# A change to a kernel

A Trainium2 kernel in Tile. Each change is traced through the code before it is run; then its result is given, and at the end why.

## The inputs

From the reference program:

~~~python
D_MODEL = 1024
BATCH = 1
SEQ = 512
DEPTH = 1
MIX_WIDTH = D_MODEL
ATTN_WIDTH = MIX_WIDTH // 2
SSM_WIDTH = MIX_WIDTH - ATTN_WIDTH
HEAD_DIM = 64
N_HEADS = ATTN_WIDTH // HEAD_DIM
DILATED_BRANCHES = ((128, 1), (512, 4), (2048, 16))
BLOCK = 128
SSM_GROUP = 16
N_SSM_GROUPS = SSM_WIDTH // SSM_GROUP
STATE_DIM = 64
D_FF = 2816
IN_WIDTH = 3 * ATTN_WIDTH + SSM_WIDTH
NORM_EPS = 1e-6
DT_MIN = 1e-3
DT_MAX = 1e-1
kernel_name = "hybrid_dilated_alibi_attn_s5_macaron_layer"
_drawn_inputs = setup_inputs
def setup_inputs(seed: int = 0) -> dict:
    key = jax.random.key(seed)
    ks = jax.random.split(key, 24)
    f32 = jnp.float32
    L = DEPTH
    def nrm(k, shape, scale):
        return jax.random.normal(k, shape, f32) * scale
    def gain(k):
        return 1.0 + 0.05 * jax.random.normal(k, (L, D_MODEL), f32)
    n_idx = jnp.arange(STATE_DIM, dtype=f32)
    a_re = -0.5 + 0.01 * jax.random.normal(ks[9], (L, N_SSM_GROUPS, STATE_DIM), f32)
    a_im = math.pi * n_idx + 0.01 * jax.random.normal(ks[10], (L, N_SSM_GROUPS, STATE_DIM), f32)
    log_dt = jax.random.uniform(ks[11], (L, N_SSM_GROUPS), f32,
                                math.log(DT_MIN), math.log(DT_MAX))
    return {
        "x": jax.random.normal(ks[0], (BATCH, SEQ, D_MODEL), f32),
        "ffn1_pre_g": gain(ks[1]),
        "ffn1_w_in": nrm(ks[2], (L, D_MODEL, 2 * D_FF), D_MODEL ** -0.5),
        "ffn1_w_out": nrm(ks[3], (L, D_FF, D_MODEL), D_FF ** -0.5),
        "ffn1_post_g": gain(ks[4]),
        "mix_pre_g": gain(ks[5]),
        "w_mix_in": nrm(ks[6], (L, D_MODEL, IN_WIDTH), D_MODEL ** -0.5),
        "a_re": a_re,
        "a_im": a_im,
        "log_dt": log_dt,
        "b_re": nrm(ks[12], (L, N_SSM_GROUPS, STATE_DIM, SSM_GROUP), (2 * SSM_GROUP) ** -0.5),
        "b_im": nrm(ks[13], (L, N_SSM_GROUPS, STATE_DIM, SSM_GROUP), (2 * SSM_GROUP) ** -0.5),
        "c_re": nrm(ks[14], (L, N_SSM_GROUPS, SSM_GROUP, STATE_DIM), (2 * STATE_DIM) ** -0.5),
        "c_im": nrm(ks[15], (L, N_SSM_GROUPS, SSM_GROUP, STATE_DIM), (2 * STATE_DIM) ** -0.5),
        "d_skip": nrm(ks[16], (L, SSM_WIDTH), 1.0),
        "w_glu": nrm(ks[17], (L, SSM_WIDTH, SSM_WIDTH), SSM_WIDTH ** -0.5),
        "b_glu": nrm(ks[18], (L, SSM_WIDTH), 0.01),
        "w_mix_out": nrm(ks[19], (L, MIX_WIDTH, D_MODEL), MIX_WIDTH ** -0.5),
        "mix_post_g": gain(ks[20]),
        "ffn2_pre_g": gain(ks[21]),
        "ffn2_w_in": nrm(ks[22], (L, D_MODEL, 2 * D_FF), D_MODEL ** -0.5),
        "ffn2_w_out": nrm(ks[23], (L, D_FF, D_MODEL), D_FF ** -0.5),
        "ffn2_post_g": gain(ks[7]),
    }
def setup_inputs(seed=0):
    import zlib
    import numpy as np
    out = dict(_drawn_inputs(seed))
    spreads = {}
    factors = {'a_re': 64.0,
     'b_re': 2.797,
     'b_im': 2.776,
     'c_re': 2.782,
     'c_im': 2.766,
     'b_glu': 23.458,
     'ffn2_post_g': 3.628}
    for name, (base, spread) in spreads.items():
        noise = np.random.default_rng([zlib.crc32(name.encode()), seed]).standard_normal(out[name].shape)
        drawn = base * np.exp(spread * noise) if base else spread * noise
        out[name] = __import__('jax').numpy.asarray(drawn.astype(out[name].dtype))
    for name, factor in factors.items():
        out[name] = (out[name] * factor).astype(out[name].dtype)
    return out
~~~

## The kernel

This version passes the check below. Parts that the changes do not touch are left out, as marked.

~~~python
import math
from contextlib import ExitStack
import concourse.bass as bass
import concourse.tile as tile
from concourse import mybir
from concourse.masks import make_identity
F32 = mybir.dt.float32
F32R = mybir.dt.float32r
I32 = mybir.dt.int32
AF = mybir.ActivationFunctionType
ALU = mybir.AluOpType
AX = mybir.AxisListType
PSUM = bass.MemoryType.PSUM
DRAM = bass.MemoryType.DRAM
P = 128
S = 512
D = 1024
KD = D // P
FF = 2816
NF = FF // P
FMAIN = ((0, 7), (7, 7), (14, 4))
NT = 4
FLAST = ((0, 6), (6, 6), (12, 6))
QOFF = (0, 128, 384, 768, 1280)
RING = 8
HT = S // 2
H = 8
E = 64
NP = 16
T = 4
NCH = S // T
SC = 8
SI = NCH // SC
EPS = 1e-6
BIG = 1e30
class Layer:
    def __init__(self, ctx, tc, a):
        self.tc, self.nc, self.a = tc, tc.nc, a
        pool = lambda n, b, **k: ctx.enter_context(tc.tile_pool(name=n, bufs=b, **k))
        self.cst = pool("cst", 1)
        self.big = pool("big", 6)
        self.wp = pool("wp", 2)
        self.tp = pool("tp", 4)
# ... lines 44 to 47 left out
        self.ident = self.cst.tile([P, P], F32, name="ident")
        make_identity(nc, self.ident)
        self.ones = self.cst.tile([P, 2], F32, name="ones")
        nc.vector.memset(self.ones, 1.0)
        self.mhalf = self.cst.tile([P, 4], F32, name="mhalf")
        nc.scalar.activation(out=self.mhalf, in_=self.ones[:, :1].to_broadcast([P, 4]), func=AF.Copy, scale=-0.5)
        self.mone = self.cst.tile([P, 4], F32, name="mone")
        nc.vector.memset(self.mone, -1.0)
        self.sm = self.cst.tile([P, 52], F32, name="sm")
        self.gh = self.cst.tile([P, 52], F32, name="gh")
    def g(self, i, k, half=False):
        return (self.gh if half else self.sm)[:, 8 * i + k:8 * i + k + 1]
    def b16(self, name, dt=F32):
        return self.big.tile([P, KD, S], dt, name=name, tag="b16")
    def ktiles(self, name, dt=F32):
        t = self.b16(name, dt)
        f = lambda k: t[:, k]
        f.pair = lambda s: t[:, s]
        return f
    def bank(self, name):
        return self.ps.tile([P, S], F32, name=name, tag="bank")
    def tmp(self, name, dt=F32):
        return self.tp.tile([P, S], dt, name=name, tag="tmp")
    def wtiles(self, n, into=None):
        raw = self.wp.tile([P, 1024], F32, name="wraw", tag="wraw", bufs=3)
        if into is None:
            into = [self.wp.tile([P, 1024], F32R, name=t, tag=t, bufs=4) for t in ("whi", "wlo")]
        return [t[:, :n] for t in (raw, *into)]
    def wsplit(self, raw, hi, lo, pool=False, fix=lambda i: i):
        fix(self.nc.scalar.copy(out=hi, in_=raw))
        eng = self.nc.gpsimd if pool else self.nc.vector
        fix(eng.tensor_tensor(out=lo, in0=raw, in1=hi.bitcast(F32), op=ALU.subtract))
    def load(self, src, shape, into=None, pool=False):
        raw, hi, lo = self.wtiles(shape[0] * shape[1], into)
        self.nc.sync.dma_start(out=raw, in_=src)
        self.wsplit(raw, hi, lo, pool)
        v = lambda t: t.rearrange("p (k m) -> p k m", m=shape[1])
        return v(hi), v(lo)
    def tail_weights(self, pool):
        self.tw = [pool.tile([P, KD * NT * P], F32R, name="tw", tag=f"tw{i}", bufs=1) for i in range(2)]
    def load_tail(self, src, c, pool):
        sl = slice(c * 2 * NT * P, (c + 1) * 2 * NT * P)
        self.load(src[c], (2 * NT, P), [t[:, sl] for t in self.tw], pool)
    def fix(self, i):
        return self.tc.keep_in_program_order(i)
    def dma(self, **k):
        return self.fix(self.nc.sync.dma_start(**k))
    def mm(self, *a, fixed=True, **k):
        i = self.nc.tensor.matmul(*a, **k)
        if fixed:
            self.fix(i)
    def mm3(self, out, lh, ll, rh, rl, first, last, fixed=True):
        self.mm(out, lhsT=lh, rhs=rh, start=first, stop=False, fixed=fixed)
        self.mm(out, lhsT=lh, rhs=rl, start=False, stop=False, fixed=fixed)
        self.mm(out, lhsT=ll, rhs=rh, start=False, stop=last, fixed=fixed)
    def mmk(self, o, w, xh, xl, fixed=True, hooks={}):
        for k in range(KD):
            self.mm3(o, w[0][:, k], w[1][:, k], xh(k), xl(k), k == 0, k == KD - 1, fixed)
            if k in hooks:
                hooks[k]()
    def split(self, hi, lo, src, scale=None, fix=lambda i: i):
        nc = self.nc
        if scale is None:
            nc.scalar.copy(out=hi, in_=src)
            nc.vector.tensor_tensor(out=lo, in0=src, in1=hi.bitcast(F32), op=ALU.subtract)
        else:
            fix(nc.scalar.activation(out=hi, in_=src, func=AF.Copy, scale=scale))
            fix(nc.vector.scalar_tensor_tensor(out=lo, in0=src, scalar=scale, in1=hi.bitcast(F32),
                                               op0=ALU.mult, op1=ALU.subtract))
    def sq_acc(self, acc, src, first, eng=None, fix=lambda i: i):
        nc = self.nc
        t = acc
        if not first:
            t = self.tmp("sq")[:, :src.shape[-1]]
        fix(nc.scalar.activation(out=t, in_=src, func=AF.Square))
        if not first:
            i = (eng or nc.vector).tensor_tensor(out=acc, in0=acc, in1=t, op=ALU.add)
            if eng is nc.gpsimd:
                self.fix(i)
    def fold(self, acc, eng, fix):
        fix(eng.tensor_tensor(out=acc[:, :HT], in0=acc[:, :HT], in1=acc[:, HT:], op=ALU.add))
    def rstd(self, acc, y4, r, h0=0, h1=4, folded=False):
# ... lines 130 to 132 left out
        def sums(more=(), fix=lambda i: i, fixp=None):
# ... lines 134 to 141 left out
            v = self.sp.tile([P, 4], F32, name="nv", tag="nv")[:, :n]
# ... lines 143 to 145 left out
        def spread(fix=lambda i: i):
            rp = self.bank("rp")
            for b in range(n):
                self.mm(rp[:, b * P:(b + 1) * P], lhsT=y[:, b:b + 1].to_broadcast([P, P]),
                        rhs=self.ident, start=True, stop=True)
            if r is not None:
                fix(nc.scalar.copy(out=r[:, h0 * P:h1 * P], in_=rp[:, :n * P]))
            return rp[:, :n * P]
        return sums, spread
    def rtiles(self):
        return (self.cst.tile([P, 4], F32, name="r4", tag="r4", bufs=2),
                self.cst.tile([P, S], F32, name="rs", tag="rstd", bufs=2))
    def acct(self):
        return self.cst.tile([P, S], F32, name="acc", tag="acc", bufs=3)
# ... lines 160 to 163 left out
        self.xh, self.xl = self.ktiles("xh", F32R), self.ktiles("xl", F32R)
# ... lines 165 to 206 left out
        r4, r = self.rtiles()
        return o, r4, r, self.rstd(acc, r4, r)
    def boundary(self, y, tail, ipost, half, inext, chunks):
        nc = self.nc
        w = [self.load(c, (KD, P), pool=i % 2 == 1) for i, c in enumerate(chunks)]
        tw = [t.rearrange("p (m k j) -> p m k j", k=NT, j=P) for t in self.tw]
        hs = [slice(0, HT), slice(HT, S)]
        xh, xl = self.ktiles("xh", F32R), self.ktiles("xl", F32R)
        acc2 = self.acct()
        n4, nr = self.rtiles()
        o = [self.bank("first") for _ in w]
        p4 = self.sp.tile([P, 4], F32, name="p4", tag="p4")
        bank, acc = [None], [self.acct(), self.acct()]
# ... lines 220 to 222 left out
        def product(h, m):
            if m % 2 == 0 or m == 7:
                bank[0] = self.bank("yt").rearrange("p (m t) -> p m t", m=2)
            b = bank[0][:, m % 2 if m < 6 else 0]
            for k in range(NT):
                th, tl = tail(k)
                self.mm3(b, tw[0][:, m, k], tw[1][:, m, k], th[:, hs[h]], tl[:, hs[h]], k == 0, k == NT - 1)
            return bank[0]
        def gather(h, m, n, b, fix=lambda i: i):
            ym = y.pair(slice(m, m + n))[:, :, hs[h]]
            fix(nc.vector.tensor_tensor(out=ym, in0=b[:, :n], in1=ym, op=ALU.add))
        def squares(h, m, n, eng, fix=lambda i: i):
            m2 = slice(m % 2, m % 2 + n)
            t = (acc[h] if m == 0 else self.tmp("sq")).rearrange("p (m t) -> p m t", m=2)[:, m2]
            fix(nc.scalar.activation(out=t, in_=y.pair(slice(m, m + n))[:, :, hs[h]], func=AF.Square))
            if m and eng:
                ac = acc[h].rearrange("p (m t) -> p m t", m=2)[:, m2]
                (fix if eng is V else fx)(eng.tensor_tensor(out=ac, in0=ac, in1=t, op=ALU.add))
            return t.rearrange("p m t -> p (m t)")
        def prep(h, k, fix=lambda i: i):
            t = y(k)[:, hs[h]]
            xk = self.x(k)[:, hs[h]]
            fix(nc.vector.scalar_tensor_tensor(out=t, in0=t, scalar=self.g(ipost, k, half), in1=rr[h],
                                               op0=ALU.mult, op1=ALU.mult))
            fix(nc.vector.tensor_tensor(out=xk, in0=t, in1=xk, op=ALU.add))
            self.split(xh(k)[:, hs[h]], xl(k)[:, hs[h]], xk, self.g(inext, k), fix)
            self.sq_acc(acc2[:, hs[h]], xk, k == 0, nc.gpsimd)
        def begin(h, k, only=None):
            for i in range(len(w)) if only is None else (only,):
                self.mm3(o[i][:, hs[h]], w[i][0][:, k], w[i][1][:, k], xh(k)[:, hs[h]], xl(k)[:, hs[h]],
                         k == 0, k == KD - 1)
        V, G, fx = nc.vector, nc.gpsimd, self.fix
        b2 = [self.bank("yt")[:, :HT] for _ in range(2)]
        for ks in (range(NT - 1), (NT - 1,)):
            for m in range(2):
                for k in ks:
                    th, tl = tail(k)
                    self.mm3(b2[m], tw[0][:, m, k], tw[1][:, m, k], th[:, hs[0]], tl[:, hs[0]], k == 0, k == NT - 1)
        for m in range(2):
            gather(0, m, 1, b2[m].unsqueeze(1))
        squares(0, 0, 2, V)
# ... lines 264 to 305 left out
        self.xh, self.xl = xh, xl
        return o, n4, nr, pre[1]
    def ffn_chunks(self, w_in):
        return [w_in[c] for c in (0, NF, 1, NF + 1)]
    def ffn(self, n, first, scope, params):
        nc = self.nc
        last = not params
        w_in, w_out, w_tail = (self.a[n + t] for t in "iot")
        early = scope.enter_context(ExitStack())
        hook = self.tokens_first(scope) if last else self.ssm_params(early)
        o0, _, r, late = first
# ... lines 317 to 328 left out
        def products(f):
            o[f] = []
            for i, c in enumerate((f, NF + f)):
                w = self.ahead.pop(0) if self.ahead else self.load(w_in[c], (KD, P), pool=i == 1)
                b = self.bank("gu")
                self.mmk(b, w, self.xh, self.xl, hooks=between.get((f, i), other[i]))
                o[f].append(b)
        def hidden(f):
            gt, ut = self.tmp("gt"), self.tmp("ut")
            nc.vector.tensor_tensor(out=gt, in0=o[f][0], in1=r, op=ALU.mult)
            nc.scalar.activation(out=gt, in_=gt, func=AF.Silu)
            nc.vector.tensor_tensor(out=ut, in0=o[f][1], in1=r, op=ALU.mult)
            nc.vector.tensor_tensor(out=ut, in0=ut, in1=gt, op=ALU.mult)
            self.split(ah(f % RING), al(f % RING), ut)
        def outp(i):
            f0, nf = FMAIN[i]
            for m in range(KD):
                wh, wl = self.load(w_out[m][:, f0:f0 + nf, :].rearrange("p k m -> p (k m)"), (nf, P), pool=m % 2 == 1)
                b = self.bank("yo")
                for k in range(nf):
                    s = (f0 + k) % RING
                    self.mm3(b, wh[:, k], wl[:, k], ah(s), al(s), k == 0, k == nf - 1)
                if i == 0:
                    nc.scalar.copy(out=y(m), in_=b)
                else:
                    nc.vector.tensor_tensor(out=y(m), in0=b, in1=y(m), op=ALU.add)
# ... lines 355 to 370 left out
        for f in range(NF):
# ... lines 372 to 387 left out
            if f == NF - NT:
                for _ in hook:
                    pass
                early.close()
                self.tail_weights(scope.enter_context(self.tc.tile_pool(name="bd" + n, bufs=1)))
            if f >= NF - NT:
                self.load_tail(w_tail, f - (NF - NT), f % 2 == 1)
        tail = lambda k: (ah((NF - NT + k) % RING), al((NF - NT + k) % RING))
        if last:
            return self.finish(y, tail)
        outp(2)
        return y, tail
    def tokens_first(self, scope):
        nc = self.nc
        pool = scope.enter_context(self.tc.tile_pool(name="fin", bufs=1))
        xt = self.ktiles("xt")
        self.xt = lambda b, d: xt(2 * b + d)
        self.gt = pool.tile([P, 2, S], F32, name="gt")
# ... lines 406 to 412 left out
                nc.scalar.copy(out=self.xt(b, d), in_=o)
    def finish(self, y, tail):
        nc, V, fx = self.nc, self.nc.vector, self.fix
        tw = [t.rearrange("p (k d c) -> p k d c", k=NT, d=2) for t in self.tw]
        sums = self.sp.tile([P, 4, 2], F32, name="sums", tag="sums")
        rs = self.sp.tile([P, 4], F32, name="rs", tag="rs")
        o, yg = {}, {}
        def product(b, d, k0=0, k1=NT):
            if k0 == 0:
                o[b, d] = self.bank("yt")
            ts = slice(b * P, (b + 1) * P)
            for k in range(k0, k1):
                th, tl = tail(k)
                self.mm3(o[b, d], th[:, ts], tl[:, ts], tw[0][:, k, d], tw[1][:, k, d], k == 0, k == NT - 1)
        def gather(b, d):
            fx(V.tensor_tensor(out=y(b, d), in0=o[b, d], in1=y(b, d), op=ALU.add))
            fx(nc.scalar.activation(out=self.tmp("sq"), in_=y(b, d), func=AF.Square, accum_out=sums[:, b, d:d + 1]))
        def gain(b, d):
            yg[b, d] = self.wp.tile([P, S], F32, name="yg", tag="whi", bufs=4)
            fx(V.tensor_tensor(out=yg[b, d], in0=y(b, d), in1=self.gt[:, d], op=ALU.mult))
        def half_sum(b):
            fx(V.tensor_scalar(out=sums[:, b, :1], in0=sums[:, b, :1], scalar1=4.0 / D, scalar2=4.0 * EPS,
                               op0=ALU.mult, op1=ALU.add))
        def scale(b):
            fx(V.scalar_tensor_tensor(out=sums[:, b, :1], in0=sums[:, b, 1:], scalar=4.0 / D, in1=sums[:, b, :1],
                                      op0=ALU.mult, op1=ALU.add))
            fx(nc.gpsimd.tensor_tensor(out=rs[:, b:b + 1], in0=sums[:, b, :1], in1=self.mhalf[:, :1], op=ALU.pow))
        def final(b, d):
            fx(V.scalar_tensor_tensor(out=yg[b, d], in0=yg[b, d], scalar=rs[:, b:b + 1], in1=self.xt(b, d),
                                      op0=ALU.mult, op1=ALU.add))
            fx((nc.scalar if d else nc.sync).dma_start(
                out=self.a["out"][b * P:(b + 1) * P, d * S:(d + 1) * S], in_=yg[b, d]))
        early = [(b, d) for b in range(2) for d in range(2)]
        for b, d in early:
            product(b, d, 0, NT - 1)
        for b, d in early:
            product(b, d, NT - 1)
        for b in range(2, 4):
            for d in range(2):
                product(b, d)
        for b in range(4):
            gather(b, 0)
            gain(b, 0)
            half_sum(b)
            if b:
                final(b - 1, 0)
                final(b - 1, 1)
            gather(b, 1)
            gain(b, 1)
            scale(b)
        for d in range(2):
            final(3, d)
    def ssm_params(self, scope):
        nc, a = self.nc, self.a
        pool, pp = (scope.enter_context(self.tc.tile_pool(name=n, bufs=b)) for n, b in (("prb", 2), ("prm", 1)))
        cnt = [0]
        def new(shape=(NP,), dt=F32, tag=None, bufs=1):
            cnt[0] += 1
            n = tag or f"pp{cnt[0]}"
            return pp.tile([P] + list(shape), dt, name=f"pp{cnt[0]}", tag=n, bufs=bufs)
        V = nc.vector
        tt = lambda o, x, y, op: V.tensor_tensor(out=o, in0=x, in1=y, op=op)
        ts = lambda o, x, s1, s2, o0, o1: V.tensor_scalar(out=o, in0=x, scalar1=s1, scalar2=s2, op0=o0, op1=o1)
        stt = lambda o, x, s, y, o0, o1: V.scalar_tensor_tensor(out=o, in0=x, scalar=s, in1=y, op0=o0, op1=o1)
        MUL, ADD, SUB = ALU.mult, ALU.add, ALU.subtract
        MAGIC = 12582912.0
        ldt, ap, bt, ct = new(), new((2, NP)), new((2, NP, 16)), new((2, NP, 16))
# ... lines 480 to 483 left out
        self.dma(out=dsk[96:P], in_=a["d_skip"])
        self.dma(out=ap, in_=a["a_par"])
        self.dma(out=bt, in_=a["b_par"])
        self.dma(out=ct, in_=a["c_par"])
        def nearest(o, x, scale):
            ts(o, x, scale, MAGIC, MUL, ADD)
            V.tensor_scalar_add(o, o, -MAGIC)
# ... lines 491 to 533 left out
        dt, _ = exp(ldt)
        yield
        al, th = new(), new()
# ... lines 537 to 562 left out
        self.pw = self.cst.tile([P, 2, NP, SI], F32, name="pw")
# ... lines 564 to 590 left out
        gb = [pool.tile([P, NP, T, 2, 16], F32, name="gb", tag="b8") for _ in range(2)]
        for q in range(2):
            nc.gpsimd.memset(gb[q], 0.0)
        G = None
        for j in range(T - 1, -1, -1):
            H = tuple(new((NP, 16), tag=f"G{q}", bufs=2) for q in range(2))
            cmul(H, G or (bt[:, 0], bt[:, 1]), ab[1] if G else f, bc=bc16)
            G = H
# ... lines 599 to 605 left out
        self.w1d = self.dr.tile([P, 2, NP, P], F32, name="w1d")
        self.w2d = self.dr.tile([P, 2, NP, P], F32, name="w2d")
        self.kd = self.dr.tile([32, NP, T, 32], F32, name="kd")
# ... lines 609 to 628 left out
        kb = self.bank("kb")
        for n4 in range(4):
# ... lines 631 to 637 left out
        nc.scalar.copy(out=kt, in_=kb)
        yield
        kc = self.bank("kc")
        for n4 in range(4):
# ... lines 642 to 646 left out
        z = [pool.tile([P, NP, T, 2, 16], F32, name="zb", tag="b8") for _ in range(2)]
# ... lines 648 to 661 left out
    def attn_scores(self, ap, hp, qT, kT):
        nc = self.nc
        order = (3, 0, 2, 1)
        place = []
        for _ in range(2):
            b = [self.bank("sc") for _ in range(3)]
            place.append([b[0][:, 384:], b[1][:, :256], b[0][:, :384], b[2]])
        for t in order:
            for i in range(2):
                rows = slice(i * E, i * E + E)
                self.mm(place[i][t], lhsT=qT[rows, t * P:(t + 1) * P], rhs=kT[rows, :(t + 1) * P], start=True, stop=True)
        out = []
        for i in range(2):
            bias = ap.tile([P, S], F32, name="bias", tag="bias", bufs=2)
            nc.sync.dma_start(out=bias, in_=self.a["bias"][2 * hp + i])
            sc = ap.tile([P, 1280], F32, name="sc", tag="sc", bufs=2)
            nm, den, rd = (ap.tile([P, 4], F32, name=n, tag=n, bufs=2) for n in ("nm", "den", "rd"))
            for t in order:
                so = sc[:, QOFF[t]:QOFF[t + 1]]
                nc.vector.tensor_tensor_reduce(out=so, in0=place[i][t], in1=bias[:, 384 - t * P:], scale=1.0,
                                               scalar=3e38, op0=ALU.add, op1=ALU.min, accum_out=nm[:, t:t + 1])
                nc.scalar.activation(out=so, in_=so, func=AF.Exp, bias=nm[:, t:t + 1], scale=-1.0,
                                     accum_out=den[:, t:t + 1])
            if hp < 2:
                nc.vector.reciprocal(out=rd, in_=den)
            else:
                nc.gpsimd.tensor_tensor(out=rd, in0=den, in1=self.mone, op=ALU.pow)
            for t in range(4):
                so = sc[:, QOFF[t]:QOFF[t + 1]]
                if hp < 2:
                    nc.vector.tensor_scalar_mul(so, so, rd[:, t:t + 1])
                else:
                    nc.scalar.activation(out=so, in_=so, func=AF.Copy, scale=rd[:, t:t + 1])
            out.append(sc)
        return out
    def attn_turn(self, ap, sc):
        nc = self.nc
        b = [self.bank("pt") for _ in range(3)]
        pt = ap.tile([P, 1280], F32, name="ptt", tag="ptt", bufs=2)
        place = (0, 512, 1024, 896)
        for kb in (0, 1, 3, 2):
            for t in range(kb, 4):
                i, o = divmod(place[kb] + (t - kb) * P, S)
                c = QOFF[t] + kb * P
                self.fix(nc.tensor.transpose(b[i][:, o:o + P], sc[:, c:c + P], self.ident))
        for i, n in enumerate((512, 512, 256)):
            nc.scalar.copy(out=pt[:, i * S:i * S + n], in_=b[i][:, :n])
        return [pt[:, place[kb]:place[kb] + (4 - kb) * P] for kb in range(4)]
    def attn_values(self, po, pt, vn):
        for kb in range(4):
            for i in range(2):
                self.mm(po[i * E:i * E + E, kb * P:], lhsT=vn[:, kb, i * E:i * E + E], rhs=pt[i][kb],
                        start=kb == 0, stop=kb == 3)
    def mix_chunks(self):
        return [self.a["wmi"][c] for c in range(12, 16)]
    def mix(self, first, scope):
        early = scope.enter_context(ExitStack())
        ap = early.enter_context(self.tc.tile_pool(name="att", bufs=2))
        nc, a, tc = self.nc, self.a, self.tc
        dr = self.dr
        xh, xl = self.xh, self.xl
        o0, r4, r, late = first
        ud = dr.tile([4, P, T, NCH], F32, name="ud")
        def proj(c, hooks={}, w=None):
            w = w or self.load(a["wmi"][c], (KD, P))
            o = self.bank("prj")
            for k in range(KD):
                self.mm3(o, w[0][:, k], w[1][:, k], xh(k), xl(k), k == 0, k == KD - 1)
                if k in hooks:
                    hooks[k]()
                if k == 3 and not hooks:
                    yield
            t = pr[c] = ap.tile([P, S], F32, name="qkvT"[c // 4] + "T", tag="qk", bufs=5)
            if c < 4:
                self.fix(nc.vector.scalar_tensor_tensor(out=t, in0=o, scalar=-0.125, in1=r, op0=ALU.mult, op1=ALU.mult))
            else:
                self.fix(nc.vector.tensor_tensor(out=t, in0=o, in1=r, op=ALU.mult))
            yield
        pr = {}
        um = self.b16("um").rearrange("p (a n) (b c) -> p a (n b) c", a=2, c=P)
        U, M = um[:, 0], um[:, 1]
        self.fix(nc.gpsimd.memset(M, 0.0))
# ... lines 744 to 746 left out
        for _ in proj(0, {3: late[0], 7: late[1]}):
# ... lines 748 to 759 left out
            nc.scalar.dma_start(out=w1[:, c], in_=self.w1d[:, c])
        for _ in proj(4, w=w4):
            pass
        def turn_v(hp):
            o = self.bank("vt")
            for b in range(4):
                self.fix(nc.tensor.transpose(o[:, b * P:(b + 1) * P], pr[8 + hp][:, b * P:(b + 1) * P], self.ident))
            vn[hp] = ap.tile([P, 4, P], F32, name="vn", tag="vn", bufs=2)
            nc.scalar.copy(out=vn[hp].rearrange("p b c -> p (b c)"), in_=o)
        Hs = self.b16("Hs").rearrange("p (q n) (b k) -> p q (n b) k", q=2, k=NCH)
        ends = ap.tile([P, 2, NP, SC], F32, name="ends", tag="ends", bufs=1)
        def states(n4):
            for c in range(2):
                b = self.bank("st")
                for n in range(4):
                    self.mm(b[:, n * NCH:(n + 1) * NCH], lhsT=w1[:, c, n4 + n], rhs=U[:, n4 + n], start=True, stop=True)
                b = b.rearrange("p (n k) -> p n k", k=NCH)
                nc.scalar.copy(out=Hs[:, c, n4:n4 + 4, SC:], in_=b[:, :, :NCH - SC])
                nc.scalar.copy(out=ends[:, c, n4:n4 + 4], in_=b[:, :, NCH - SC:])
        def outputs(n4):
            w2 = self.wp.tile([P, 2, 4, P], F32, name="w2", tag="wraw", bufs=3)
            nc.sync.dma_start(out=w2, in_=self.w2d[:, :, 4 * n4:4 * n4 + 4])
            b = self.bank("ys")
            for t in range(T):
                ct = slice(t * 32, (t + 1) * 32)
                for q in (None, 0, 1):
                    for n in range(4):
                        i = 4 * n4 + n
                        o = b[n * 32:(n + 1) * 32, t * NCH:(t + 1) * NCH]
                        if q is None:
                            self.mm(o, lhsT=M[:, i, ct], rhs=U[:, i], start=True, stop=False)
                        else:
                            self.mm(o, lhsT=w2[:, q, n, ct], rhs=Hs[:, q, i], start=False, stop=q == 1)
            t, z = self.tmp("ge"), zg[:, n4]
            nc.scalar.activation(out=t, in_=b, func=AF.Square)
            nc.vector.scalar_tensor_tensor(out=t, in0=t, scalar=1.0 / 0.044715, in1=b, op0=ALU.add, op1=ALU.mult)
            nc.scalar.activation(out=t, in_=t, func=AF.Tanh, scale=0.044715 * math.sqrt(2.0 / math.pi))
            nc.vector.scalar_tensor_tensor(out=z, in0=t, scalar=1.0, in1=b, op0=ALU.add, op1=ALU.mult)
            self.split(zt[:, n4], zt[:, 4 + n4], z)
            nc.scalar.mul(z, z, 0.25)
        mo = {}
        def out_attn(m, ks=range(4)):
            if m not in mo:
                mo[m] = self.bank("mo"), self.load(a["wmoa"][m], (4, P))
            o, (wh, wl) = mo[m]
            for k in ks:
                self.mm3(o, wh[:, k], wl[:, k], cat[:, k], cat[:, 4 + k], k == 0, k == 3)
            if 3 in ks:
                nc.scalar.copy(out=y(m), in_=o)
        def pieces():
            for c in (1, 5, 8, 2, 6, 9, 3, 7, 10, 11):
                yield from proj(c)
        fill = pieces()
        f = lambda n=1: [next(fill, None) for _ in range(n)]
        vn = {}
        scores = lambda hp: self.attn_scores(ap, hp, pr[hp], pr[4 + hp])
        turn = lambda sc: self.attn_turn(ap, sc)
        def values(hp, pt):
            po = self.bank("pv")
            self.attn_values(po, pt, vn[hp])
            self.split(cat[:, hp], cat[:, 4 + hp], po)
        f()
        sc = scores(0)
        f(3)
        pt = [turn(sc[0])]
        f()
        pt.append(turn(sc[1]))
        f()
        sc = scores(1)
        states(0)
        states(4)
        turn_v(0)
        states(8)
        states(12)
        cat = self.b16("cat", F32R)
        scan = self.scan(ap, Hs, ends)
        def go(n=1):
            for _ in range(n):
                next(scan, None)
        def fg(n=1):
            for _ in range(n):
                f()
                go()
        values(0, pt)
        go(2)
        pt = [turn(sc[0])]
        fg()
        pt.append(turn(sc[1]))
        fg(5)
        for hp in (2, 3):
            sc = scores(hp)
            fg()
            turn_v(hp - 1)
            fg()
            values(hp - 1, pt)
            if hp == 2:
                go()
                pt = [turn(sc[0])]
                fg()
                pt.append(turn(sc[1]))
                fg(3)
        go(7)
        pt = [turn(sc[0]), turn(sc[1])]
        y = self.ktiles("ymix")
        out_attn(0, range(3))
        go()
        turn_v(3)
        out_attn(1, range(3))
        values(3, pt)
        go()
        out_attn(2, range(3))
        early.close()
        bdm = scope.enter_context(self.tc.tile_pool(name="bdm", bufs=1))
        self.tail_weights(bdm)
        zg = bdm.tile([P, 4, S], F32, name="zg")
        zt = self.b16("zz", F32R)
        tail = lambda c: self.load_tail(a["wmot"], c, False)
        for m in range(3):
            out_attn(m, (3,))
        go()
        out_attn(3)
        for n4 in range(4):
            outputs(n4)
            if n4 < 3:
                if n4 == 0:
                    go()
                out_attn(4 + n4)
                tail(n4)
        st = self.b16("so", F32R)
        so = [st[:, :4], st[:, 4:]]
        wg = [[v[:, 4 * m:4 * m + 4] for v in w] for w in (self.load(a["wgl"][m2], (8, P)) for m2 in range(2))
              for m in range(2)]
        og = {}
        def glu(m, ks=range(4)):
            if m not in og:
                og[m] = self.bank("gl")
            for k in ks:
                self.mm3(og[m], wg[m][0][:, k], wg[m][1][:, k], zt[:, k], zt[:, 4 + k], k == 0, k == 3)
            if 3 in ks:
                t = self.tmp("gt")
                nc.scalar.activation(out=t, in_=og[m], func=AF.Tanh, scale=0.25, bias=self.gh[:, 48 + m:49 + m])
                t2 = self.tmp("go")
                nc.vector.scalar_tensor_tensor(out=t2, in0=t, scalar=1.0, in1=zg[:, m], op0=ALU.add, op1=ALU.mult)
                v = lambda w: w.rearrange("p (s i j) -> p j i s", j=T, s=SC)
                self.split(v(so[0][:, m]), v(so[1][:, m]), t2.rearrange("p (j i s) -> p j i s", j=T, s=SC))
        for m in range(2):
            glu(m, range(3))
        for m in range(2):
            glu(m, (3,))
        glu(2)
        tail(3)
        glu(3)
        out_attn(7)
        return y, lambda i: (so[0][:, i], so[1][:, i])
    def scan(self, ap, Hs, ends):
        V = self.nc.vector
        tt = lambda o, x, y, op: self.fix(V.tensor_tensor(out=o, in0=x, in1=y, op=op))
        MUL, ADD, SUB = ALU.mult, ALU.add, ALU.subtract
        nb = 4
        h = Hs.rearrange("p q n (i s) -> p q n i s", s=SC)
        pw = self.pw
        def tmp(shape):
            t = ap.tile([P, nb * (SI - 1) * SC], F32, name="sx", tag="scan", bufs=3)
            n = math.prod(shape)
            names = " ".join("abcd"[:len(shape)])
            return t[:, :n].rearrange(f"p ({names}) -> p {names}", **dict(zip("abcd", shape)))
        def step(dst, src, pr, pi, shape):
            full = [2] + shape
            both = lambda v: v.unsqueeze(1).to_broadcast([P] + full)
            t1, t2 = tmp(full), tmp(full)
            tt(t1, both(pr), src, MUL)
            tt(t2, both(pi), src, MUL)
            tt(dst, dst, t1, ADD)
            tt(dst[:, 0], dst[:, 0], t2[:, 1], SUB)
            tt(dst[:, 1], dst[:, 1], t2[:, 0], ADD)
        b1 = lambda v: v.unsqueeze(2).to_broadcast([P, NP, SC])
        for i in range(1, SI):
            step(ends if i == SI - 1 else h[:, :, :, i + 1], h[:, :, :, i], b1(pw[:, 0, :, 0]), b1(pw[:, 1, :, 0]),
                 [NP, SC])
            yield
        self.fix(V.memset(h[:, :, :, 0, :1], 0.0))
        self.fix(V.tensor_copy(out=h[:, :, :, 0, 1:], in_=ends[:, :, :, :SC - 1]))
        yield
        for s in range(2, SC):
            step(h[:, :, :, 0, s], h[:, :, :, 0, s - 1], pw[:, 0, :, SI - 1], pw[:, 1, :, SI - 1], [NP])
            yield
        for n in range(0, NP, nb):
            nn = slice(n, n + nb)
            shape = [nb, SI - 1, SC]
            c = h[:, :, nn, 0]
            bp = lambda q: pw[:, q, nn, :SI - 1].unsqueeze(3).to_broadcast([P] + shape)
            bc = lambda q: c[:, q].unsqueeze(2).to_broadcast([P] + shape)
            d = h[:, :, nn, 1:]
            for q in range(2):
                t1, t2 = tmp(shape), tmp(shape)
                tt(t1, bp(0), bc(q), MUL)
                tt(t2, bp(1), bc(1 - q), MUL)
                tt(d[:, q], d[:, q], t1, ADD)
                tt(d[:, q], d[:, q], t2, SUB if q == 0 else ADD)
            yield
    def run(self, parts="fmg"):
        a = self.a
        nxt = {"f": (0, self.ffn_chunks(a["w1i"])), "m": (2, self.mix_chunks()), "g": (4, self.ffn_chunks(a["w2i"]))}
        post = {"f": (1, True), "m": (3, False)}
        ipre, chunks = nxt[parts[0]]
        first = self.start(chunks, ipre)
        for p, q in zip(parts, parts[1:] + " "):
            with ExitStack() as scope:
                if p == "m":
                    out = self.mix(first, scope)
                else:
                    out = self.ffn("w1" if p == "f" else "w2", first, scope, p == "f")
                if p != "g":
                    first = self.boundary(*out, *post[p], *nxt[q])
_SHAPES_OUT = (S, D)
def pack(i):
# ... lines 976 to 979 left out
    def two(w):
        return c(w[:, :, :-NT]), c(w[:, :, -NT:].reshape(4, 2, P, NT, P).transpose(0, 2, 1, 3, 4)).reshape(4, P, -1)
# ... lines 982 to 993 left out
    o["smalls"] = c(np.concatenate([o["smalls"], o["w1i"][0, :, :P]], 1))
    wm = i["w_mix_in"][0]
    o["wmi"] = mt(wm).reshape(16, P, D)
    wo, o["wmot"] = two(mt(i["w_mix_out"][0]))
    o["wmoa"] = wo.reshape(KD, P, 4 * P)
    o["wgl"] = c(mt(i["w_glu"][0]).reshape(2, 2, P, 4 * P).transpose(0, 2, 1, 3)).reshape(2, P, 8 * P)
    st = lambda v: v.reshape(NP, 2, E, *v.shape[2:]).swapaxes(0, 1)
    gp = lambda v: np.moveaxis(st(v), 2, 1).reshape(P, NP, *v.shape[2:])
# ... lines 1002 to 1014 left out
def kernel(**inputs):
# ... lines 1016 to 1020 left out
    aps = {n: nc.dram_tensor(n, v.shape, mybir.dt.from_np(v.dtype), kind="ExternalInput").ap()
           for n, v in arrays.items()}
    aps["out"] = nc.dram_tensor("out", _SHAPES_OUT, F32, kind="ExternalOutput").ap()
# ... lines 1024 to 1029 left out
~~~

## The check

Each version is built for the chip and then run in the instruction-level simulator with its race detector on. The run must end, and the outputs must be finite and agree with the reference within bounds. A version can fail by a data race, a semaphore race, a deadlock, NaN or inf, wrong values, a read of memory that it has not written, or a refusal by the build. The simulator fills memory that was never written with NaN and refuses most reads of bytes that still belong to an earlier tile. Tile gives a tile its slot at its first write; tiles of one tag take their slots in the order in which the code first writes them, while other ready work may be reordered; a deadlock over slots is found when the kernel is built.

## Change 1, to the kernel above

~~~diff
--- before.py
+++ after.py
@@ -83,11 +83,11 @@
         self.wsplit(raw, hi, lo, pool)
         v = lambda t: t.rearrange("p (k m) -> p k m", m=shape[1])
         return v(hi), v(lo)
-    def tail_weights(self, pool):
-        self.tw = [pool.tile([P, KD * NT * P], F32R, name="tw", tag=f"tw{i}", bufs=1) for i in range(2)]
-    def load_tail(self, src, c, pool):
-        sl = slice(c * 2 * NT * P, (c + 1) * 2 * NT * P)
-        self.load(src[c], (2 * NT, P), [t[:, sl] for t in self.tw], pool)
+    def load_tail(self, tp, src, c, pool):
+        if c == 0:
+            self.tw = []
+        self.tw.append([tp.tile([P, 2 * NT * P], F32R, name="tw", tag=f"tw{c}{i}", bufs=1) for i in range(2)])
+        self.load(src[c], (2 * NT, P), self.tw[c], pool)
     def fix(self, i):
         return self.tc.keep_in_program_order(i)
     def dma(self, **k):
@@ -209,7 +209,7 @@
     def boundary(self, y, tail, ipost, half, inext, chunks):
         nc = self.nc
         w = [self.load(c, (KD, P), pool=i % 2 == 1) for i, c in enumerate(chunks)]
-        tw = [t.rearrange("p (m k j) -> p m k j", k=NT, j=P) for t in self.tw]
+        tw = lambda i, m, k: self.tw[m // 2][i].rearrange("p (m k j) -> p m k j", k=NT, j=P)[:, m % 2, k]
         hs = [slice(0, HT), slice(HT, S)]
         xh, xl = self.ktiles("xh", F32R), self.ktiles("xl", F32R)
         acc2 = self.acct()
@@ -226,7 +226,7 @@
             b = bank[0][:, m % 2 if m < 6 else 0]
             for k in range(NT):
                 th, tl = tail(k)
-                self.mm3(b, tw[0][:, m, k], tw[1][:, m, k], th[:, hs[h]], tl[:, hs[h]], k == 0, k == NT - 1)
+                self.mm3(b, tw(0, m, k), tw(1, m, k), th[:, hs[h]], tl[:, hs[h]], k == 0, k == NT - 1)
             return bank[0]
         def gather(h, m, n, b, fix=lambda i: i):
             ym = y.pair(slice(m, m + n))[:, :, hs[h]]
@@ -257,7 +257,7 @@
             for m in range(2):
                 for k in ks:
                     th, tl = tail(k)
-                    self.mm3(b2[m], tw[0][:, m, k], tw[1][:, m, k], th[:, hs[0]], tl[:, hs[0]], k == 0, k == NT - 1)
+                    self.mm3(b2[m], tw(0, m, k), tw(1, m, k), th[:, hs[0]], tl[:, hs[0]], k == 0, k == NT - 1)
         for m in range(2):
             gather(0, m, 1, b2[m].unsqueeze(1))
         squares(0, 0, 2, V)
@@ -389,9 +389,9 @@
                 for _ in hook:
                     pass
                 early.close()
-                self.tail_weights(scope.enter_context(self.tc.tile_pool(name="bd" + n, bufs=1)))
+                tp = scope.enter_context(self.tc.tile_pool(name="bd" + n, bufs=1))
             if f >= NF - NT:
-                self.load_tail(w_tail, f - (NF - NT), f % 2 == 1)
+                self.load_tail(tp, w_tail, f - (NF - NT), f % 2 == 1)
         tail = lambda k: (ah((NF - NT + k) % RING), al((NF - NT + k) % RING))
         if last:
             return self.finish(y, tail)
@@ -413,7 +413,7 @@
                 nc.scalar.copy(out=self.xt(b, d), in_=o)
     def finish(self, y, tail):
         nc, V, fx = self.nc, self.nc.vector, self.fix
-        tw = [t.rearrange("p (k d c) -> p k d c", k=NT, d=2) for t in self.tw]
+        tw = lambda i, k, d: self.tw[k][i][:, d * S:(d + 1) * S]
         sums = self.sp.tile([P, 4, 2], F32, name="sums", tag="sums")
         rs = self.sp.tile([P, 4], F32, name="rs", tag="rs")
         o, yg = {}, {}
@@ -423,7 +423,7 @@
             ts = slice(b * P, (b + 1) * P)
             for k in range(k0, k1):
                 th, tl = tail(k)
-                self.mm3(o[b, d], th[:, ts], tl[:, ts], tw[0][:, k, d], tw[1][:, k, d], k == 0, k == NT - 1)
+                self.mm3(o[b, d], th[:, ts], tl[:, ts], tw(0, k, d), tw(1, k, d), k == 0, k == NT - 1)
         def gather(b, d):
             fx(V.tensor_tensor(out=y(b, d), in0=o[b, d], in1=y(b, d), op=ALU.add))
             fx(nc.scalar.activation(out=self.tmp("sq"), in_=y(b, d), func=AF.Square, accum_out=sums[:, b, d:d + 1]))
@@ -707,14 +707,15 @@
         for i, n in enumerate((512, 512, 256)):
             nc.scalar.copy(out=pt[:, i * S:i * S + n], in_=b[i][:, :n])
         return [pt[:, place[kb]:place[kb] + (4 - kb) * P] for kb in range(4)]
-    def attn_values(self, po, pt, vn):
+    def attn_values(self, po, pt, vn, hp):
         for kb in range(4):
             for i in range(2):
-                self.mm(po[i * E:i * E + E, kb * P:], lhsT=vn[:, kb, i * E:i * E + E], rhs=pt[i][kb],
+                self.mm(po[i * E:i * E + E, kb * P:], lhsT=vn[:, kb, (2 * hp + i) * E:(2 * hp + i + 1) * E], rhs=pt[i][kb],
                         start=kb == 0, stop=kb == 3)
     def mix_chunks(self):
         return [self.a["wmi"][c] for c in range(12, 16)]
     def mix(self, first, scope):
+        sx = scope.enter_context(self.tc.tile_pool(name="scan", bufs=2))
         early = scope.enter_context(ExitStack())
         ap = early.enter_context(self.tc.tile_pool(name="att", bufs=2))
         nc, a, tc = self.nc, self.a, self.tc
@@ -731,12 +732,25 @@
                     hooks[k]()
                 if k == 3 and not hooks:
                     yield
-            t = pr[c] = ap.tile([P, S], F32, name="qkvT"[c // 4] + "T", tag="qk", bufs=5)
+            t = pr[c] = ap.tile([P, S], F32, name="qkT"[c // 4] + "T", tag="qk", bufs=4)
             if c < 4:
                 self.fix(nc.vector.scalar_tensor_tensor(out=t, in0=o, scalar=-0.125, in1=r, op0=ALU.mult, op1=ALU.mult))
             else:
                 self.fix(nc.vector.tensor_tensor(out=t, in0=o, in1=r, op=ALU.mult))
             yield
+        def proj_v(b0):
+            o = [self.bank("prv") for _ in range(2)]
+            for k in range(KD):
+                wh, wl = wv[k // 2]
+                for b in range(2):
+                    ts = slice((b0 + b) * P, (b0 + b + 1) * P)
+                    self.mm3(o[b], xh(k)[:, ts], xl(k)[:, ts], wh[:, k % 2], wl[:, k % 2], k == 0, k == KD - 1)
+                if k % 2:
+                    if k == KD - 1:
+                        for b in range(2):
+                            nc.scalar.activation(out=vn[:, b0 + b], in_=o[b], func=AF.Copy,
+                                                 scale=r4[:, b0 + b:b0 + b + 1])
+                    yield
         pr = {}
         um = self.b16("um").rearrange("p (a n) (b c) -> p a (n b) c", a=2, c=P)
         U, M = um[:, 0], um[:, 1]
@@ -760,14 +774,8 @@
             nc.scalar.dma_start(out=w1[:, c], in_=self.w1d[:, c])
         for _ in proj(4, w=w4):
             pass
-        def turn_v(hp):
-            o = self.bank("vt")
-            for b in range(4):
-                self.fix(nc.tensor.transpose(o[:, b * P:(b + 1) * P], pr[8 + hp][:, b * P:(b + 1) * P], self.ident))
-            vn[hp] = ap.tile([P, 4, P], F32, name="vn", tag="vn", bufs=2)
-            nc.scalar.copy(out=vn[hp].rearrange("p b c -> p (b c)"), in_=o)
         Hs = self.b16("Hs").rearrange("p (q n) (b k) -> p q (n b) k", q=2, k=NCH)
-        ends = ap.tile([P, 2, NP, SC], F32, name="ends", tag="ends", bufs=1)
+        ends = sx.tile([P, 2, NP, SC], F32, name="ends", tag="ends", bufs=1)
         def states(n4):
             for c in range(2):
                 b = self.bank("st")
@@ -777,15 +785,15 @@
                 nc.scalar.copy(out=Hs[:, c, n4:n4 + 4, SC:], in_=b[:, :, :NCH - SC])
                 nc.scalar.copy(out=ends[:, c, n4:n4 + 4], in_=b[:, :, NCH - SC:])
         def outputs(n4):
-            w2 = self.wp.tile([P, 2, 4, P], F32, name="w2", tag="wraw", bufs=3)
-            nc.sync.dma_start(out=w2, in_=self.w2d[:, :, 4 * n4:4 * n4 + 4])
+            w2 = w2s[n4]
             b = self.bank("ys")
+            bt = b.rearrange("p (s i t) -> p t i s", s=SC, t=T)
             for t in range(T):
                 ct = slice(t * 32, (t + 1) * 32)
                 for q in (None, 0, 1):
                     for n in range(4):
                         i = 4 * n4 + n
-                        o = b[n * 32:(n + 1) * 32, t * NCH:(t + 1) * NCH]
+                        o = bt[n * 32:(n + 1) * 32, t]
                         if q is None:
                             self.mm(o, lhsT=M[:, i, ct], rhs=U[:, i], start=True, stop=False)
                         else:
@@ -797,94 +805,106 @@
             nc.vector.scalar_tensor_tensor(out=z, in0=t, scalar=1.0, in1=b, op0=ALU.add, op1=ALU.mult)
             self.split(zt[:, n4], zt[:, 4 + n4], z)
             nc.scalar.mul(z, z, 0.25)
-        mo = {}
+        mo, wm = {}, {}
         def out_attn(m, ks=range(4)):
+            if m // 2 not in wm:
+                wm[m // 2] = self.load(a["wmoa"][m // 2], (8, P))
             if m not in mo:
-                mo[m] = self.bank("mo"), self.load(a["wmoa"][m], (4, P))
-            o, (wh, wl) = mo[m]
+                mo[m] = self.bank("mo")
+            o, (wh, wl) = mo[m], wm[m // 2]
             for k in ks:
-                self.mm3(o, wh[:, k], wl[:, k], cat[:, k], cat[:, 4 + k], k == 0, k == 3)
+                i = 4 * (m % 2) + k
+                self.mm3(o, wh[:, i], wl[:, i], cat[:, k], cat[:, 4 + k], k == 0, k == 3)
             if 3 in ks:
                 nc.scalar.copy(out=y(m), in_=o)
         def pieces():
-            for c in (1, 5, 8, 2, 6, 9, 3, 7, 10, 11):
+            for c in (1, 5):
+                yield from proj(c)
+            wv.extend(self.load(a["wmv"][k2], (2, S)) for k2 in range(4))
+            for b in (0, 2):
+                yield from proj_v(b)
+            for c in (2, 6, 3, 7):
                 yield from proj(c)
         fill = pieces()
         f = lambda n=1: [next(fill, None) for _ in range(n)]
-        vn = {}
+        wv = []
         scores = lambda hp: self.attn_scores(ap, hp, pr[hp], pr[4 + hp])
         turn = lambda sc: self.attn_turn(ap, sc)
         def values(hp, pt):
             po = self.bank("pv")
-            self.attn_values(po, pt, vn[hp])
-            self.split(cat[:, hp], cat[:, 4 + hp], po)
+            self.attn_values(po, pt, vn, hp)
+            nc.scalar.copy(out=cat[:, hp], in_=po)
+            return lambda: self.fix(nc.vector.tensor_tensor(out=cat[:, 4 + hp], in0=po, in1=cat[:, hp].bitcast(F32),
+                                                            op=ALU.subtract))
         f()
         sc = scores(0)
+        vn = ap.tile([P, 4, S], F32, name="vn", tag="vn", bufs=1)
         f(3)
-        pt = [turn(sc[0])]
-        f()
-        pt.append(turn(sc[1]))
-        f()
-        sc = scores(1)
-        states(0)
-        states(4)
-        turn_v(0)
-        states(8)
-        states(12)
+        pt = [turn(sc[0]), turn(sc[1])]
+        for n4 in range(0, NP, 4):
+            states(n4)
         cat = self.b16("cat", F32R)
-        scan = self.scan(ap, Hs, ends)
+        scan = self.scan(sx, Hs, ends)
         def go(n=1):
             for _ in range(n):
                 next(scan, None)
-        def fg(n=1):
-            for _ in range(n):
+        def fg(*n):
+            for i in n:
                 f()
-                go()
-        values(0, pt)
+                go(i)
+        fg(1, 1, 1, 2)
+        sc = scores(1)
+        fg(1, 1, 1, 1)
+        low = values(0, pt)
+        go()
+        low()
+        fg(1)
+        pt = [turn(sc[0])]
+        fg(1)
+        pt.append(turn(sc[1]))
+        fg(1, 1)
+        low = values(1, pt)
+        go()
+        low()
+        sc = scores(2)
+        fg(1, 1, 2, 2)
+        pt = [turn(sc[0]), turn(sc[1])]
+        sc = scores(3)
+        y = self.ktiles("ymix")
         go(2)
-        pt = [turn(sc[0])]
-        fg()
-        pt.append(turn(sc[1]))
-        fg(5)
-        for hp in (2, 3):
-            sc = scores(hp)
-            fg()
-            turn_v(hp - 1)
-            fg()
-            values(hp - 1, pt)
-            if hp == 2:
-                go()
-                pt = [turn(sc[0])]
-                fg()
-                pt.append(turn(sc[1]))
-                fg(3)
-        go(7)
+        out_attn(0, (0, 1))
+        out_attn(1, (0, 1))
+        low = values(2, pt)
+        go(2)
+        low()
+        out_attn(2, (0, 1))
+        go()
+        for m in range(3):
+            out_attn(m, (2,))
         pt = [turn(sc[0]), turn(sc[1])]
-        y = self.ktiles("ymix")
-        out_attn(0, range(3))
         go()
-        turn_v(3)
-        out_attn(1, range(3))
-        values(3, pt)
-        go()
-        out_attn(2, range(3))
+        out_attn(3, range(3))
+        low = values(3, pt)
         early.close()
         bdm = scope.enter_context(self.tc.tile_pool(name="bdm", bufs=1))
-        self.tail_weights(bdm)
+        w2s = [bdm.tile([P, 2, 4, P], F32, name="w2", tag=f"tw{3 - n // 2}{n % 2}", bufs=1) for n in range(4)]
+        for n in range(4):
+            self.dma(out=w2s[n], in_=self.w2d[:, :, 4 * n:4 * n + 4])
         zg = bdm.tile([P, 4, S], F32, name="zg")
         zt = self.b16("zz", F32R)
-        tail = lambda c: self.load_tail(a["wmot"], c, False)
-        for m in range(3):
+        tail = lambda c: self.load_tail(bdm, a["wmot"], c, False)
+        out_attn(4, range(3))
+        go()
+        low()
+        for m in range(5):
             out_attn(m, (3,))
-        go()
-        out_attn(3)
+            if m % 2:
+                go()
+        go(9)
         for n4 in range(4):
             outputs(n4)
-            if n4 < 3:
-                if n4 == 0:
-                    go()
-                out_attn(4 + n4)
-                tail(n4)
+        for c in range(2):
+            tail(c)
         st = self.b16("so", F32R)
         so = [st[:, :4], st[:, 4:]]
         wg = [[v[:, 4 * m:4 * m + 4] for v in w] for w in (self.load(a["wgl"][m2], (8, P)) for m2 in range(2))
@@ -900,18 +920,17 @@
                 nc.scalar.activation(out=t, in_=og[m], func=AF.Tanh, scale=0.25, bias=self.gh[:, 48 + m:49 + m])
                 t2 = self.tmp("go")
                 nc.vector.scalar_tensor_tensor(out=t2, in0=t, scalar=1.0, in1=zg[:, m], op0=ALU.add, op1=ALU.mult)
-                v = lambda w: w.rearrange("p (s i j) -> p j i s", j=T, s=SC)
-                self.split(v(so[0][:, m]), v(so[1][:, m]), t2.rearrange("p (j i s) -> p j i s", j=T, s=SC))
-        for m in range(2):
+                self.split(so[0][:, m], so[1][:, m], t2)
+        for m in range(4):
             glu(m, range(3))
-        for m in range(2):
+        for c in range(2, 4):
+            tail(c)
+        for m in range(4):
             glu(m, (3,))
-        glu(2)
-        tail(3)
-        glu(3)
-        out_attn(7)
+        for m in range(5, KD):
+            out_attn(m)
         return y, lambda i: (so[0][:, i], so[1][:, i])
-    def scan(self, ap, Hs, ends):
+    def scan(self, sx, Hs, ends):
         V = self.nc.vector
         tt = lambda o, x, y, op: self.fix(V.tensor_tensor(out=o, in0=x, in1=y, op=op))
         MUL, ADD, SUB = ALU.mult, ALU.add, ALU.subtract
@@ -919,7 +938,7 @@
         h = Hs.rearrange("p q n (i s) -> p q n i s", s=SC)
         pw = self.pw
         def tmp(shape):
-            t = ap.tile([P, nb * (SI - 1) * SC], F32, name="sx", tag="scan", bufs=3)
+            t = sx.tile([P, nb * (SI - 1) * SC], F32, name="sx", tag="scan", bufs=2)
             n = math.prod(shape)
             names = " ".join("abcd"[:len(shape)])
             return t[:, :n].rearrange(f"p ({names}) -> p {names}", **dict(zip("abcd", shape)))
@@ -956,7 +975,7 @@
                 tt(t2, bp(1), bc(1 - q), MUL)
                 tt(d[:, q], d[:, q], t1, ADD)
                 tt(d[:, q], d[:, q], t2, SUB if q == 0 else ADD)
-            yield
+                yield
     def run(self, parts="fmg"):
         a = self.a
         nxt = {"f": (0, self.ffn_chunks(a["w1i"])), "m": (2, self.mix_chunks()), "g": (4, self.ffn_chunks(a["w2i"]))}
@@ -994,8 +1013,9 @@
     o["smalls"] = c(np.concatenate([o["smalls"], o["w1i"][0, :, :P]], 1))
     wm = i["w_mix_in"][0]
     o["wmi"] = mt(wm).reshape(16, P, D)
+    o["wmv"] = c(wm[:, D:D + S].reshape(4, 2, P, S).transpose(0, 2, 1, 3)).reshape(4, P, 2 * S)
     wo, o["wmot"] = two(mt(i["w_mix_out"][0]))
-    o["wmoa"] = wo.reshape(KD, P, 4 * P)
+    o["wmoa"] = c(wo.reshape(4, 2, P, 4 * P).transpose(0, 2, 1, 3)).reshape(4, P, 8 * P)
     o["wgl"] = c(mt(i["w_glu"][0]).reshape(2, 2, P, 4 * P).transpose(0, 2, 1, 3)).reshape(2, P, 8 * P)
     st = lambda v: v.reshape(NP, 2, E, *v.shape[2:]).swapaxes(0, 1)
     gp = lambda v: np.moveaxis(st(v), 2, 1).reshape(P, NP, *v.shape[2:])
~~~

### Trace

1. Hunks in order.
- `load_tail`: `self.tw` becomes four pairs of [P,1024] tiles, tags `tw{c}{i}`, instead of two [P,4096] tiles.
- `boundary`, `finish`: `tw` becomes an index function.
- `ffn`: the pool `tp` is opened at f = 18 and passed on.
- `attn_values`: head columns come from a wide `vn`.
- `mix`: new pool `sx`; `qk` bufs 5 to 4; new `proj_v`; `turn_v` removed; `ends` moves to `sx`.
- `outputs`: `w2` tiles come from `w2s`; PSUM output is strided.
- `out_attn`: paired weights `wm`. `values`: the low half is deferred.
- The sequence, the tail and `glu` order change; `so` loses its permutation.
- `scan`: `sx` pool, bufs 2, yield moved into the q loop.
- `pack`: `wmv` added, `wmoa` regrouped.

2. Does the split tail address the same weights? `two` gives [4,P,2,NT,P] chunks, so chunk c holds m = 2c, 2c+1 in order (m k j). `self.tw[m // 2][i]...[:, m % 2, k]` for m=0 takes chunk 0 half 0; m=5 takes chunk 2 half 1; m=7 chunk 3 half 1. In `finish` the old order (k d c) has 1024 per k, hence chunk = k, and `[:, d * S:(d + 1) * S]` picks d. `if c == 0: self.tw = []` resets per phase, and `tp` is bound at f=18 before its first use. Both agree.

3. Does the scan finish before `outputs`? Yields: 15 (i=1..15), 1, 6 (s=2..7), then 4×2=8, total 30. Calls: `fg(1,1,1,2)` 5, `fg(1,1,1,1)` 9, go 10, fg 11, fg 12, `fg(1,1)` 14, go 15, `fg(1,1,2,2)` 21, go(2) 23, go(2) 25, go 26, go 27, go 28, m=1 and m=3 give 30, and `go(9)` drains it. Hs is complete before the first `outputs(0)`. The q-loop reads `h[...,0]` through `c` and writes only `h[...,1:]`, so the extra yield changes nothing.

4. Do the pieces arrive before their readers? Yields: proj 1 and 5 make 4, two `proj_v` make 8, four more proj make 8; total 20. f() plus f(3) gives 4, so `pr[1]`, `pr[5]` exist; fg×4 gives 8 (`proj_v(0)`), `scores(1)`; fg×4 gives 12, `proj_v(2)` finished, its activations issued before its last yield; then `values(0)` reads `vn`. Calls 13 to 16 make `pr[2]`, `pr[6]` before `scores(2)`; 17 to 20 make `pr[3]`, `pr[7]` before `scores(3)`. `vn` and `wv` are bound before call 5, where `wv` is first needed.

5. Is V right? `wmv` is `wm[:, D:D + S]`, columns 1024 to 1535, which are V; row block 2·k2+j sits at `wh[:, k % 2]`. Output [tokens 128, 512] = x-tile transposed times weights, and each row is multiplied by `r4[:, b0+b]`. `spread` broadcasts column b of `y` over tokens b*P.., so a token's value lies on its partition. The lines relating `y` to `y4` are left out of `rstd` and are not guessed; the printed call passes `r4` as that argument, and `late[0]`, `late[1]` run in `proj(0)`. Old `vn[hp]` columns i*E become (2hp+i)*E: chunk 8+hp began at hp*128. ScalarE reading PSUM with a [P,1] scale and writing SBUF is legal.

6. Slots in program order.
- `qk`: pr0,4,1,5 fill four; pr2 comes after `scores(0)`, pr3 after `scores(1)`; enough.
- `whi`/`wlo`, 4: `wv` takes all four at call 5, with proj 1 and 5 already finished; proj(2) loads at call 13, after `proj_v(2)`. Later `wm0..2`, then two `wgl` loads after m=0..3 are done: wm2+2=3; wm3 is the fourth.
- `sc`, `ptt`, 2 each: both turns of hp precede `scores(hp+1)`, except that hp's pair is always wholly turned first; each `values(hp)` precedes the turns of hp+1.
- `scan`, bufs 2: t1 and t2 of a step are read before the next step's writes, all fixed on VectorE.

7. PSUM banks, if there are eight (the pool line is left out). `prv` holds 2 only across scan trips. At `scores(3)` no `mo` bank is open. Then mo0, mo1, po, mo2; the two turns need 3 each with 3 held, and each turn's ScalarE copies free its banks. Next mo3, po and mo4: 6 held. Glu holds 4. No cycle appears: no bank waits on a later instruction.

8. Could `low` be read late or lost? `values` copies the high half and returns a closure with its own `po`. `out_attn(0, (0, 1))` follows lows 0 and 1; `(2,)` follows low 2; `(3,)` follows low 3. It touches no `att` tile, so running after `early.close()` is harmless.

9. Does strided `outputs` keep accumulation and order? `bt` maps position s*64+i*4+t to [t,i,s]. The rhs column is i*8+s, matching the scan's `(i s)`. The old `so` view sent (j,i,s) to s*64+i*4+j, so dropping the permutation is consistent through `zg`, `zt` and `t2`. Per quadrant n, each t runs start, q=0, q=1 before t+1's start. The Trainium skill (PSUM) says a start clears bits, not data, over bank and quadrant, and a strided output sets bits only on the columns it addresses; finished t columns survive. The out has shape [32,16,8] against an rhs of 128 columns: element counts match. No printed line shows the builder requiring equal rank.

10. `w2s` tags: n=0,1 take tw30, tw31; n=2,3 take tw20, tw21. Tails 0 and 1 use fresh tw0x, tw1x; tails 2 and 3 come after `outputs(3)` and glu's first parts. Each is 4096 bytes. The DMAs wait for `att` to release, and all readers of `att` are issued before the close.

11. Big tiles: `ymix` is first written at `out_attn(0,(3,))`, after xh and xl are finished; `zz` follows, then `so` after `outputs(3)` frees um and Hs. Order and count match the old code.

12. SBUF. att plus sx: vn 4096 to 8192, qk 10240 to 8192, scan 5760 to 3840, net +128 bytes. Visible sum: big 98304, wp 45056, tp 8192, cst about 13400, att plus sx about 46000, total about 211000 of about 212,800. Hidden tiles keep this from being exact; growth is only 128 bytes. In the tail bdm 40960 plus sx 4864 is below att plus sx.

13. `pack`: `wmoa` [4,P,2,512], index 4*(m%2)+k, matches `out_attn`.

14. Nothing fails in the printed lines. The riskiest new access is the strided PSUM write in `outputs`; `p (s i t) -> p t i s` together with the dropped `v` closes it. Residual doubt lies in the 128 bytes of space and the 3-D matmul output. Forecast: the version passes.

Verdict before the run: it passes the check (chance of passing: 83 in 100).

### Result

The version passed the check. It also gave the right result on a Trainium2 chip.

## Why change 1 passed

A near version deadlocked:

~~~text
DeadlockException: Deadlock detected!
Tile whi_4605 (needed by I-4608, InstTensorCopy from kernel.py::77) is waiting for a slot of tag 'whi' (without tag= or offset=, a tile's tag is its name) of pool 'wp' (bufs=4); all of that tag's slots are held by whi_4448, whi_4461, whi_4497, whi_4565.
Tile wraw_4953 (needed by I-4954, InstDMACopy from kernel.py::82) is waiting for a slot of tag 'wraw' (without tag= or offset=, a tile's tag is its name) of pool 'wp' (bufs=3); all of that tag's slots are held by wraw_4604, wraw_4899, wraw_4905.
If the tiles on a line above must be live at the same time, raise bufs= for their tag or give some of them another tag.
[cut]
~~~

From that version to this one:

~~~diff
--- before.py
+++ after.py
@@ -806,11 +806,14 @@
             self.split(zt[:, n4], zt[:, 4 + n4], z)
             nc.scalar.mul(z, z, 0.25)
-        mo = {}
+        mo, wm = {}, {}
         def out_attn(m, ks=range(4)):
+            if m // 2 not in wm:
+                wm[m // 2] = self.load(a["wmoa"][m // 2], (8, P))
             if m not in mo:
-                mo[m] = self.bank("mo"), self.load(a["wmoa"][m], (4, P))
-            o, (wh, wl) = mo[m]
+                mo[m] = self.bank("mo")
+            o, (wh, wl) = mo[m], wm[m // 2]
             for k in ks:
-                self.mm3(o, wh[:, k], wl[:, k], cat[:, k], cat[:, 4 + k], k == 0, k == 3)
+                i = 4 * (m % 2) + k
+                self.mm3(o, wh[:, i], wl[:, i], cat[:, k], cat[:, 4 + k], k == 0, k == 3)
             if 3 in ks:
                 nc.scalar.copy(out=y(m), in_=o)
@@ -1013,5 +1016,5 @@
     o["wmv"] = c(wm[:, D:D + S].reshape(4, 2, P, S).transpose(0, 2, 1, 3)).reshape(4, P, 2 * S)
     wo, o["wmot"] = two(mt(i["w_mix_out"][0]))
-    o["wmoa"] = wo.reshape(KD, P, 4 * P)
+    o["wmoa"] = c(wo.reshape(4, 2, P, 4 * P).transpose(0, 2, 1, 3)).reshape(4, P, 8 * P)
     o["wgl"] = c(mt(i["w_glu"][0]).reshape(2, 2, P, 4 * P).transpose(0, 2, 1, 3)).reshape(2, P, 8 * P)
     st = lambda v: v.reshape(NP, 2, E, *v.shape[2:]).swapaxes(0, 1)
~~~

The place most open to breakage is the `whi`/`wlo` ring (`bufs=4`). The new sequence opens m = 0, 1, 2, 3 and then calls `out_attn(4, range(3))`, all before the first `out_attn(m, (3,))`.

In the near version `mo[m]` loaded `(4, P)` for each m, so four unfinished products held all four slots: very likely whi_4448, whi_4461, whi_4497 and whi_4565. The tile of m = 4, likely whi_4605, then waited at the copy in `wsplit`. Matmuls go through `self.fix`, so on TensorE the k = 3 matmuls of m = 0 stand behind those of m = 4. No slot could be freed. wraw_4604, likely the raw input of the blocked copy, stayed held, and wraw_4953 queued behind it; the owners of the other two wraw tiles are not named.

Here `if m // 2 not in wm` loads one `(8, P)` tile per pair, still 1024 elements per partition. m = 0 to 4 therefore need three tiles. wm2 stays for m = 5, the two `wgl` loads make three, and wm3 makes four. The regrouped `wmoa` matches `i = 4 * (m % 2) + k`.

The check states that a slot is granted at the first write. That it is freed only after the last reader is not stated there, but it fits the four slots that the message shows as still held. The kernel before the change opened only m = 0 to 2 before their k = 3 parts, so three tiles sufficed.

The trace in hindsight. Step 6 decided it: "Later `wm0..2`, then two `wgl` loads after m=0..3 are done: wm2+2=3; wm3 is the fourth" is a count that the pass bears out; the near version's message shows that one tile per m overfills the same ring. 

The scan has 15+1+6+8 = 30 yields and the pieces 20. The space change is 4096-2048-1920 = +128 bytes, and the visible sum is about 210,800.

Step 14 named the strided PSUM write as riskiest; the near run shows the slot ring to be another narrow place. The pass settles both of its doubts: the space fits, and the 3-D matmul output is accepted and right, on the chip too. Step 5 rested on `rstd`, step 7 on eight banks, and step 12 on tiles in left-out lines.

To carry over. When a reordering keeps more partial products open on an in-order engine, count the weight tiles that all of them hold at the moment the next one loads, against `bufs` of that tag. The tile of an unfinished product is not free until its last matmul, which may stand behind the new load's readers.
